# A change to a kernel

A Trainium2 kernel in Tile for eight cores. Each change is traced through the code before it is run; then its result is given, and at the end why.

## The inputs

From the reference program:

~~~python
D_MODEL = 2048
BATCH = 1
SEQ = 512
DEPTH = 2
N_MIXERS = 2
GRID_W = 64
N_META = 16
NORM_EPS = 1e-6
ATTN_HEADS = 16
ATTN_KV_HEADS = 8
ATTN_GROUP = ATTN_HEADS // ATTN_KV_HEADS
ATTN_HEAD_DIM = 128
ATTN_WIDTH = ATTN_HEADS * ATTN_HEAD_DIM
ATTN_KV_WIDTH = ATTN_KV_HEADS * ATTN_HEAD_DIM
ATTN_IN = 2 * ATTN_WIDTH + 2 * ATTN_KV_WIDTH
Q_BLOCK = 128
ROPE_THETA = 10000.0
ROPE_AXIS_DIM = ATTN_HEAD_DIM // 2
GLA_HEADS = 4
GLA_KEY_DIM = D_MODEL // 2
GLA_VALUE_DIM = D_MODEL
GLA_HEAD_K = GLA_KEY_DIM // GLA_HEADS
GLA_HEAD_V = GLA_VALUE_DIM // GLA_HEADS
GLA_GATE_RANK = 16
GLA_GATE_NORMALIZER = 16.0
GLA_CHUNK = 64
GLA_IN = 2 * GLA_KEY_DIM + 2 * GLA_VALUE_DIM + 2 * GLA_GATE_RANK
N_ATTN_LAYERS = (DEPTH + 1) // 2
N_GLA_LAYERS = DEPTH // 2
kernel_name = "hybrid_attn_gla_interleaved_encoder"
_drawn_inputs = setup_float32
def setup_float32(seed: int = 0) -> dict:
    key = jax.random.key(0)
    ks = jax.random.split(key, 13)
    f32 = jnp.float32
    nrm = lambda k, shape, scale: jax.random.normal(k, shape, f32) * scale
    return {
        "x": nrm(ks[0], (BATCH, SEQ, D_MODEL), 1.0),
        "meta_tokens": nrm(ks[1], (N_META, D_MODEL), 1.0),
        "pre_norm": 1.0 + nrm(ks[2], (DEPTH, D_MODEL), 0.02),
        "post_norm": 1.0 + nrm(ks[3], (DEPTH, D_MODEL), 0.02),
        "attn_w_in": nrm(ks[4], (N_ATTN_LAYERS, D_MODEL, ATTN_IN), D_MODEL ** -0.5),
        "attn_q_norm": 1.0 + nrm(ks[5], (N_ATTN_LAYERS, ATTN_HEAD_DIM), 0.02),
        "attn_k_norm": 1.0 + nrm(ks[6], (N_ATTN_LAYERS, ATTN_HEAD_DIM), 0.02),
        "attn_w_out": nrm(ks[7], (N_ATTN_LAYERS, ATTN_WIDTH, D_MODEL), ATTN_WIDTH ** -0.5),
        "gla_w_in": nrm(ks[8], (N_GLA_LAYERS, D_MODEL, GLA_IN), D_MODEL ** -0.5),
        "gla_gk_up": nrm(ks[9], (N_GLA_LAYERS, 2, GLA_GATE_RANK, GLA_KEY_DIM), GLA_GATE_RANK ** -0.5),
        "gla_gk_bias": nrm(ks[10], (N_GLA_LAYERS, 2, GLA_KEY_DIM), 0.1),
        "gla_o_norm": 1.0 + nrm(ks[11], (N_GLA_LAYERS, GLA_HEAD_V), 0.02),
        "gla_w_out": nrm(ks[12], (N_GLA_LAYERS, GLA_VALUE_DIM, D_MODEL), GLA_VALUE_DIM ** -0.5),
    }
def setup_float32(seed=0):
    import zlib
    import numpy as np
    out = dict(_drawn_inputs(seed))
    spreads = {}
    factors = {'attn_k_norm': 2.782, 'gla_o_norm': 4.811}
    for name, (base, spread) in spreads.items():
        noise = np.random.default_rng([zlib.crc32(name.encode()), seed]).standard_normal(out[name].shape)
        drawn = base * np.exp(spread * noise) if base else spread * noise
        out[name] = __import__('jax').numpy.asarray(drawn.astype(out[name].dtype))
    for name, factor in factors.items():
        out[name] = (out[name] * factor).astype(out[name].dtype)
    return out
def setup_inputs():
    return {k: jnp.asarray(v).astype(jnp.bfloat16) for k, v in setup_float32(0).items()}
~~~

## The kernel

This version passes the check below. Parts that the changes do not touch are left out, as marked.

~~~python
import numpy as np
import ml_dtypes
import concourse.bass as bass
from concourse import mybir
from concourse.replica_groups import get_cc_xor_peer_info
BF = mybir.dt.bfloat16
F = mybir.dt.float32
AF = mybir.ActivationFunctionType
OP = mybir.AluOpType
AX = mybir.AxisListType
GROUPS = [list(range(8))]
L = 528
EPS = 1e-6
LO = (0, 272)
WID = (272, 256)
TILES = (((16, 128, 0), (144, 128, 1), (0, 16, 4)), ((0, 128, 2), (128, 128, 3)))
OFF = (16, 144, 272, 400, 0)
def input_shard_spec():
    sh = ("core_a", "core_b", "hbm")
    return {
        "attn_w_out": (None, None, sh),
        "gla_w_out": (None, None, sh),
        "post_norm": (None, sh),
    }
def _constants():
# ... lines 26 to 44 left out
    col = np.tile(np.arange(64), 8).astype(np.float32)
# ... lines 46 to 52 left out
def kernel(tc, ins, outs):
# ... lines 54 to 62 left out
    with ExitStack() as es:
        P = es.enter_context(tc.sbuf_pool(name="persist", bufs=1))
        PS = es.enter_context(tc.psum_pool(name="psum", bufs=1))
        def big():
            return PS.tile([128, 2, 512], F, tag="big", bufs=2, name="big")
        def acc():
            return PS.tile([128, 512], F, tag="acc", bufs=2, name="acc")
        def bank(dtype=F):
            n = 512 if dtype == F else 1024
            return PS.tile([128, n], dtype, tag="bank", bufs=2, name="bank")
        def v2(ap):
            return ap.rearrange("p (a f) -> p a f", a=2)
        def half(t):
            return t[:, :, 0:264]
        pid = nc.sync.partition_id()
        hd = pid // 2
        rowsc = P.tile([42, 128], BF, name="rowsc")
        nc.scalar.dma_start(out=rowsc[0:32, :], in_=ins["pre_norm"].rearrange("a (k p) -> (a k) p", p=128))
        cfirst = P.tile([128, 384], BF, name="cfirst")
# ... lines 82 to 86 left out
        xt = P.tile([128, 4, 2048], BF, name="xt", tag="xt")
        xm = P.tile([16, 2048], BF, name="xm", tag="xm")
        W0 = P.tile([128, 16, 384], BF, name="W0", tag="W")
        W0b = P.tile([128, 16, 384], BF, name="W0b", tag="Wk")
# ... lines 91 to 93 left out
        crest = P.tile([128, 2208], BF, name="crest")
# ... lines 95 to 112 left out
        xo = P.tile([128, 4, 256], BF, name="xo")
        xom = P.tile([16, 256], BF, name="xom")
        nc.sync.dma_start(out=xo[:], in_=x_v[:, :, bass.ds(pid * 256, 256)])
        nc.sync.dma_start(out=xom[:], in_=meta_d[:, bass.ds(pid * 256, 256)])
        WO0 = P.tile([128, 16, 256], BF, name="WO0", tag="WO")
        nc.sync.dma_start(out=WO0[:], in_=wo0_d.rearrange("(k p) n -> p k n", p=128))
        w1_v = w1_d.rearrange("(k p) n -> p k n", p=128)
        WV = P.tile([128, 16, 288], BF, name="WV", tag="WV")
        nc.sync.dma_start(out=WV[:, :, 0:256], in_=w1_v[:, :, bass.ds(pid * 256 + 2048, 256)])
        nc.sync.dma_start(out=WV[:, :, 256:288], in_=w1_v[:, :, 6144:6176])
        U = P.tile([33, 512], BF, name="U")
# ... lines 124 to 127 left out
        wpb = P.tile([128, 256], BF, name="wpb")
        nc.sync.dma_start(out=wpb[:], in_=ins["post_norm"][1:2, :].to_broadcast([128, 256]))
        WQ = P.tile([128, 16, 512], BF, name="WQ", tag="xt")
# ... lines 131 to 133 left out
        WO1t = P.tile([128, 6144], BF, name="WO1", tag="W")
        WO1 = WO1t[:, 0:4096].rearrange("p (k n) -> p k n", k=16)
        GR = WO1t[:, 4096:6144].bitcast(F).rearrange("p (x j f) -> p x j f", x=2, j=2)
# ... lines 137 to 139 left out
        LNEXP = "natural_log_exp_and_others"
        nc.scalar.preload_act_table_set(LNEXP)
        epsc = P.tile([128, 1], F, name="epsc")
        nc.gpsimd.memset(epsc[:], EPS)
        cols = P.tile([128, 42], F, name="cols")
# ... lines 145 to 147 left out
        YG = [P.tile([128, 2, 8, WID[x]], BF, name=f"YG{x}", tag=f"YG{x}") for x in range(2)]
        nt = (3, 2)
        SSG = [P.tile([128, 8, nt[x]], F, name=f"SSG{x}") for x in range(2)]
        S1G = [P.tile([128, 8, nt[x]], F, name=f"S1G{x}") for x in range(2)]
        esA = ExitStack()
        A = esA.enter_context(tc.sbuf_pool(name="attn", bufs=1))
        h0 = P.tile([128, 16, L], BF, name="h0", tag="h")
        hs = P.tile([128, 16, L], BF, name="hs", tag="hs")
        ssx = A.tile([128, 5, 4], F, name="ssx")
# ... lines 157 to 159 left out
        junk = A.tile([128, 512], BF, name="junk")
# ... lines 161 to 181 left out
        cq = A.tile([128, L], BF, name="cq")
        ck = A.tile([128, L], BF, name="ck")
        nc.gpsimd.tensor_scalar(out=ck[:], in0=cosT, scalar1=cols[:, 33:34], scalar2=None, op0=OP.mult)
        nc.gpsimd.tensor_scalar(out=cq[:], in0=cosT, scalar1=cols[:, 32:33], scalar2=None, op0=OP.mult)
        swq = A.tile([128, 128], BF, name="swq")
        swk = A.tile([128, 128], BF, name="swk")
        nc.vector.tensor_scalar(out=swk[:], in0=swap, scalar1=cols[:, 33:34], scalar2=None, op0=OP.mult)
        nc.vector.tensor_scalar(out=swq[:], in0=swap, scalar1=cols[:, 32:33], scalar2=None, op0=OP.mult)
        vx = A.tile([128, 5], F, name="vx")
        nc.vector.tensor_reduce(out=vx[:], in_=ssx[:], axis=AX.X, op=OP.add)
        nc.vector.tensor_scalar(out=vx[:], in0=vx[:], scalar1=1.0 / 2048, scalar2=EPS, op0=OP.mult, op1=OP.add)
        lx = A.tile([128, 5], F, name="lx")
        nc.scalar.activation(out=lx[:], in_=vx[:], func=AF.Ln)
        rx = A.tile([128, 5], F, name="rx")
        nc.scalar.activation(out=rx[:], in_=lx[:], func=AF.Exp, scale=-0.5)
        rx2 = A.tile([128, 5], F, name="rx2")
        nc.vector.tensor_scalar(out=rx2[:], in0=rx[:], scalar1=0.5, scalar2=None, op0=OP.mult)
        rxb = A.tile([128, 5], BF, name="rxb")
        nc.vector.tensor_copy(out=rxb[:], in_=rx[:])
        ev = A.tile([128, 5], BF, name="ev")
        nc.vector.tensor_scalar(out=ev[:], in0=vx[:], scalar1=128.0 * EPS, scalar2=None, op0=OP.mult)
        def bcast_rows(dst, colsb, accumulate=False):
            for t, lo, hi, a in ((4, 0, 16, 0), (0, 0, 128, 0), (1, 0, 120, 0), (1, 120, 128, 1), (2, 0, 128, 1), (3, 0, 128, 1)):
                base = OFF[t] - a * 264
                n = 16 if t == 4 else 128
                first = t == 4 or lo == 120
                nc.tensor.matmul(dst[:, a, base + lo:base + hi], colsb[0:n, t:t + 1].to_broadcast([n, 128]), ident[0:n, lo:hi],
                                 start=first or not accumulate, stop=not accumulate, skip_group_check=accumulate)
        TA = esA.enter_context(tc.sbuf_pool(name="attn_temps", bufs=2))
        def rope_in(ps, i):
            raw = A.tile([128, L], BF, name=f"raw{i}")
            sq = A.tile([128, L], BF, name=f"sq{i}")
            for a in range(2):
                c = slice(a * 264, (a + 1) * 264)
                nc.scalar.activation(out=raw[:, c], in_=ps[a][:, 0:264], func=AF.Copy)
                nc.vector.tensor_tensor(out=sq[:, c], in0=raw[:, c], in1=raw[:, c], op=OP.mult)
            return raw, sq
        def rope(raw, sq, ctab, sw, dst):
            ms = big()
            bcast_rows(ms, ev, accumulate=True)
            for a in range(2):
                nc.tensor.matmul(ms[:, a, 0:264], ones, sq[:, a * 264:(a + 1) * 264], start=False, stop=True, skip_group_check=True)
            lg = TA.tile([128, L], F, name="lg")
            nc.scalar.activation(out=v2(lg[:]), in_=half(ms), func=AF.Ln, scale=1.0 / 128)
            nc.scalar.activation(out=lg[:], in_=lg[:], func=AF.Exp, scale=-0.5)
            sp = big()
            for a in range(2):
                nc.tensor.matmul(sp[:, a, 0:264], sw[:], raw[:, a * 264:(a + 1) * 264], start=True, stop=True)
            t1 = TA.tile([128, L], F, name="t1")
            nc.gpsimd.tensor_tensor(out=t1[:], in0=raw[:], in1=ctab[:], op=OP.mult)
            t2 = TA.tile([128, L], F, name="t2")
# ... lines 233 to 235 left out
        kT = A.tile([128, L], BF, name="kT")
        q0T = A.tile([128, L], BF, name="q0T")
        q1T = A.tile([128, L], BF, name="q1T")
# ... lines 239 to 244 left out
        def proj(col0, x):
            ps = acc()
            for k in range(16):
                nc.tensor.matmul(ps[:, 0:WID[x]], W0b[:, k, col0:col0 + 128], h0[:, k, LO[x]:LO[x] + WID[x]], start=(k == 0), stop=(k == 15))
            return ps[:, 0:WID[x]]
        vT = A.tile([128, L], BF, name="vT")
# ... lines 251 to 256 left out
        V0 = A.tile([128, 5, 128], BF, name="V0")
# ... lines 258 to 262 left out
        rxB = A.tile([128, L], F, name="rxB")
        nc.scalar.activation(out=v2(rxB[:]), in_=half(prb), func=AF.Copy)
        sg = [[A.tile([128, WID[x]], BF, name=f"sg{x}{h}") for h in range(2)] for x in range(2)]
        def gates(x):
            w, cs = WID[x], slice(LO[x], LO[x] + WID[x])
            for h in range(2):
                gr = TA.tile([128, 272], F, name="gr")
                th = TA.tile([128, 272], BF, name="th")
                nc.vector.tensor_tensor(out=gr[:, 0:w], in0=proj(128 + h * 128, x), in1=rxB[:, cs], op=OP.mult)
                tanh = nc.scalar.activation(out=th[:, 0:w], in_=gr[:, 0:w], func=AF.Tanh, scale=0.5)
                nc.vector.scalar_tensor_tensor(out=sg[x][h][:], in0=th[:, 0:w], scalar=1.0, in1=gr[:, 0:w], op0=OP.add, op1=OP.mult)
            return tanh
        SC = 128.0 ** -0.5
        PT = [A.tile([128, 5, L], BF, name=f"PT{h}") for h in range(2)]
        qT = (q0T, q1T)
        def rowmax(lhsT, n, dst):
            sc = big()
            for a in range(2):
                nc.tensor.matmul(sc[0:n, a, 0:264], lhsT, kT[:, a * 264:(a + 1) * 264], start=True, stop=True)
            nc.vector.tensor_reduce(out=dst, in_=sc[0:n, :, 0:264], axis=AX.XY, op=OP.max)
        ug = [A.tile([128, 2 * WID[x]], BF, name=f"ug{x}") for x in range(2)]
        def weights(x):
            w, cs = WID[x], slice(LO[x], LO[x] + WID[x])
            for h in range(2):
                md = A.tile([128, w], BF, name=f"md{x}{h}")
                if x == 0:
                    nc.gpsimd.memset(md[:, 0:16], 0.0)
                for i, (lo, n, t) in enumerate(TILES[x]):
                    mx = TA.tile([128, 1], F, name="mx", bufs=4)
                    rowmax(qT[h][:, OFF[t]:OFF[t] + n], n, mx[0:n, :])
                    nc.vector.tensor_scalar(out=md[0:n, lo:lo + n], in0=nident[0:n, 0:n], scalar1=mx[0:n, :], scalar2=None, op0=OP.mult)
                for sts in ((0, 1), (2, 3), (4,)):
                    p = big()
                    ns = 16 if sts[0] == 4 else 128
                    for a, st in enumerate(sts):
                        nc.tensor.matmul(p[0:ns, a, 0:w], kT[:, OFF[st]:OFF[st] + ns], qT[h][:, cs], start=True, stop=False)
                        nc.tensor.matmul(p[0:ns, a, 0:w], ones[:, 0:ns], md[:], start=False, stop=True)
                    nc.scalar.activation(out=PT[h][0:ns, sts[0]:sts[-1] + 1, cs], in_=p[0:ns, 0:len(sts), 0:w], func=AF.Exp, scale=SC)
        def pv_part(x):
            w, cs = WID[x], slice(LO[x], LO[x] + WID[x])
            for h in range(2):
# ... lines 304 to 308 left out
                rs = A.tile([128, nt[x]], F, name=f"rs{x}{h}")
# ... lines 310 to 313 left out
                hi = A.tile([128, nt[x]], BF, name=f"hi{x}{h}")
                nc.vector.tensor_copy(out=hi[:], in_=rs[:])
                lw = A.tile([128, nt[x]], BF, name=f"lw{x}{h}")
# ... lines 317 to 321 left out
                gs = TA.tile([128, 272], F, name="gs")
# ... lines 323 to 328 left out
        def colsum(dst, sq, x):
            for i, (lo, n, t) in enumerate(TILES[x]):
                for j in range(2):
                    nc.tensor.matmul(dst[0:n, i:i + 1], sq[:, j, lo:lo + n], ones[:, 0:1], start=(j == 0), stop=(j == 1))
        def stat_cols(sq, x, name):
            pool_ = P
            ssb = bank()
            colsum(ssb, sq, x)
            ss = pool_.tile([128, nt[x]], F, name=f"{name}{x}")
            if x == 0:
                nc.vector.memset(ss[:], 0.0)
                nc.vector.tensor_copy(out=ss[0:16, 2:3], in_=ssb[0:16, 2:3])
            nc.vector.tensor_copy(out=ss[:, 0:2], in_=ssb[:, 0:2])
            return ss
        def rstd_cols(src, dst, dim, name):
            l = P.tile(list(dst.shape), F, name="rl" + name)
            nc.scalar.activation(out=l[:], in_=src[:], func=AF.Ln, scale=1.0 / dim, bias=epsc[:])
            return nc.scalar.activation(out=dst[:], in_=l[:], func=AF.Exp, scale=-0.5)
        ahead = {}
        def gathered_rstd(G, x, name):
            tot = P.tile([128, nt[x]], F, name=f"tot{name}{x}")
            red = nc.vector.tensor_reduce(out=tot[:], in_=G[:].rearrange("p r t -> p t r"), axis=AX.X, op=OP.add)
            r = P.tile([128, nt[x]], F, name=f"r{name}{x}")
            rstd = rstd_cols(tot, r, 2048, f"{name}{x}")
            rb = P.tile([128, nt[x]], BF, name=f"rb{name}{x}")
# ... lines 354 to 357 left out
            rB = P.tile([128, WID[x]], BF, name=f"rB{name}{x}")
# ... lines 359 to 362 left out
        OG = [A.tile([128, 8, 2 * WID[x]], BF, name=f"OG{x}") for x in range(2)]
        yw = [P.tile([128, 2, WID[x]], BF, name=f"yw{x}") for x in range(2)]
        xoT = P.tile([128, 2, L], BF, name="xoT", tag="xoT")
        wps = P.tile([128, 2], F, name="wps")
        ys = [P.tile([128, 2 * WID[x]], BF, name=f"ys{x}") for x in range(2)]
        sqy = [P.tile([128, 2, WID[x]], BF, name=f"sqy{x}") for x in range(2)]
        def wout0_mm(x, j):
            w, py = WID[x], acc()
            for r in range(8):
                for h in range(2):
                    nc.tensor.matmul(py[:, 0:w], WO0[:, 2 * r + h, j * 128:(j + 1) * 128], OG[x][:, r, h * w:(h + 1) * w],
                                     start=(r == 0 and h == 0), stop=(r == 7 and h == 1))
            return py
        def wout0_out(x, j, py):
            w = WID[x]
            nc.vector.tensor_scalar(out=ys[x][:, j * w:(j + 1) * w], in0=py[:, 0:w], scalar1=wps[:, j:j + 1], scalar2=None, op0=OP.mult)
            nc.scalar.activation(out=sqy[x][:, j, :], in_=py[:, 0:w], func=AF.Square)
        def wout0_res(x, py):
            for j in range(2):
                nc.scalar.activation(out=yw[x][:, j, :], in_=py[j][:, 0:WID[x]], func=AF.Copy, scale=cols[:, 34 + j:35 + j])
        AG = "R p f -> S p R f"
        shared = [t[:] for t in (*OG, *SSG)] + [YG[x][:, j] for x in range(2) for j in range(2)]
# ... lines 385 to 401 left out
            def send_y(x, j):
                w = WID[x]
                cc.remote_dma_broadcast_einops(YG[x][:, j], ys[x][:, j * w:(j + 1) * w], remote_sem=sem[f"y{x}{j}"], repeat=AG)
            def send_s(x):
                ss = stat_cols(sqy[x], x, "ss")
                cc.remote_dma_broadcast_einops(SSG[x][:], ss[:], remote_sem=sem[f"s{x}"], repeat=AG)
# ... lines 408 to 433 left out
        KQ = [P.tile([128, 8, WID[x] + 256], BF, name=f"KQ{x}", tag=("Wk", "WO")[x]) for x in range(2)]
        with tc.collective(replica_groups=GROUPS, shared_outs=[t[:] for t in (*KQ, *S1G)], sems=4) as cc:
            sem = dict(zip(("t0", "t1", "k0", "k1"), cc.sems))
            esA.close()
            B = es.enter_context(tc.sbuf_pool(name="gla", bufs=1, reuse_waits="tile"))
            h1o = [B.tile([128, 2, WID[x]], BF, name=f"h1o{x}") for x in range(2)]
            sq1 = [B.tile([128, 2, WID[x]], BF, name=f"sq1{x}") for x in range(2)]
            V1 = B.tile([128, 5, 256], BF, name="V1")
            lrs = B.tile([128, 5, 32], BF, name="lrs")
            lrr = B.tile([128, 5, 32], F, name="lrr")
            r1B2 = [B.tile([128, WID[x]], F, name=f"r1B2{x}") for x in range(2)]
            lrT = B.tile([33, L], BF, name="lrT")
            g = B.tile([128, 5, 512], BF, name="g")
            T = es.enter_context(tc.sbuf_pool(name="temps", bufs=2, reuse_waits="tile"))
            h1 = P.tile([128, 16, L], BF, name="h1", tag="h")
            sgw = [B.tile([128, 2, 256], BF, name=f"sgw{x}") for x in range(2)]
            wo2 = B.tile([128, 4], F, name="wo2")
            nc.vector.tensor_scalar(out=wo2[:], in0=cols[:, 38:42], scalar1=0.5, scalar2=None, op0=OP.mult)
            nc.gpsimd.memset(lrT[32:33, :], 1.0)
            def own(x, rB):
                w = WID[x]
                for j in range(2):
                    tm = T.tile([128, 272], F, name="tmo")
                    nc.vector.tensor_tensor(out=tm[:, 0:w], in0=yw[x][:, j, :], in1=rB[:], op=OP.mult)
                    nc.vector.tensor_tensor(out=h1o[x][:, j, :], in0=tm[:, 0:w], in1=xoT[:, j, LO[x]:LO[x] + w], op=OP.add)
                nc.scalar.activation(out=sq1[x][:], in_=h1o[x][:], func=AF.Square)
                return stat_cols(sq1[x], x, "s1")
            def make_h1(x, rB, eng, r):
                w = WID[x]
                tm = T.tile([128, 2, 272], BF, name="tm" + eng.__class__.__name__)
                eng.tensor_tensor(out=tm[:, :, 0:w], in0=YG[x][:, :, r, :], in1=rB[:].unsqueeze(1).to_broadcast([128, 2, w]), op=OP.mult)
                return eng.tensor_tensor(out=h1[:, 2 * r:2 * r + 2, LO[x]:LO[x] + w], in0=tm[:, :, 0:w], in1=hs[:, 2 * r:2 * r + 2, LO[x]:LO[x] + w], op=OP.add)
            POOL_RS = (6, 7)
            def front(x, rs):
                return [make_h1(x, rpB[x], nc.vector, r) for r in rs if r not in POOL_RS]
            def front_pool(x):
                for r in POOL_RS:
                    make_h1(x, rpB[x], nc.gpsimd, r)
            def values(x):
                vt = [acc(), acc()]
                for k in range(16):
                    for i, (lo, n, t) in enumerate(TILES[x][0:2]):
                        nc.tensor.matmul(vt[i][:, 0:288], h1[:, k, OFF[t]:OFF[t] + n], WV[:, k, :], start=(k == 0), stop=(k == 15))
                return vt
            def values_1(vt, ks):
                with after(turn):
                    for k in ks:
                        for i, (lo, n, t) in enumerate(TILES[1]):
                            turn[0] = nc.tensor.matmul(vt[i][:, 0:288], h1[:, k, OFF[t]:OFF[t] + n], WV[:, k, :], start=(k == 0), stop=(k == 15))
            def meta_values():
                vt = bank()
                for k in range(16):
                    nc.tensor.matmul(vt[0:16, 0:288], h1[:, k, 0:16], WV[:, k, :], start=(k == 0), stop=(k == 15))
                return vt
            def value_evac(x, vt):
                for i, (lo, n, t) in enumerate(TILES[x]):
                    nc.vector.tensor_copy(out=lrr[0:n, t, :], in_=vt[i][0:n, 256:288])
                for i, (lo, n, t) in enumerate(TILES[x]):
                    nc.scalar.activation(out=V1[0:n, t, :], in_=vt[i][0:n, 0:256], func=AF.Copy)
            def proj_kq(x):
                w = WID[x]
                pb = big()
                ps = [pb[:, 0], pb[:, 1]]
                for a, c, lo in ((0, 128, LO[x]), (1, 0, LO[x] + w - 256)):
                    for k in range(16):
                        mm = nc.tensor.matmul(ps[a][:, 0:LO[x] + w - lo], WQ[:, k, c:c + 128], h1[:, k, lo:LO[x] + w], start=(k == 0), stop=(k == 15))
                return ps, mm
            kqs = [B.tile([128, WID[x] + 256], BF, name=f"kqs{x}") for x in range(2)]
            sent = [None, None]
            def send_kq(x, ps):
                w = WID[x]
                nc.vector.tensor_tensor(out=kqs[x][:, 0:w], in0=ps[0][:, 0:w], in1=r1B2[x][:], op=OP.mult)
                sent[x] = nc.vector.tensor_tensor(out=kqs[x][:, w:w + 256], in0=ps[1][:, 0:256], in1=r1B[x][:, w - 256:w], op=OP.mult)
                cc.remote_dma_broadcast_einops(KQ[x][:], kqs[x][:], remote_sem=sem[f"k{x}"], repeat=AG)
            turn, vl, al = [None], [None], [None]
            gps = [None, None]
            def after(last):
                return nullcontext() if last[0] is None else tc.issue_after(last[0].ins)
            def dv(fn_, **kw):
                with after(vl):
                    vl[0] = getattr(nc.vector, fn_)(**kw)
            def ac(**kw):
                with after(al):
                    al[0] = nc.scalar.activation(**kw)
            todo = [(x, d, k) for x in (1, 0) for d in range(2) for k in range(16)]
            def fill(n):
                with tc.issue_after(turn[0].ins):
                    for _ in range(n):
                        x, d, k = todo.pop(0)
                        if gps[x] is None:
                            gps[x] = acc()
                        c0, c1 = LO[x] + WID[x] - 256, LO[x] + WID[x]
                        turn[0] = nc.tensor.matmul(gps[x][:, d * 256:(d + 1) * 256], WQ[:, k, 256 + d * 128:256 + (d + 1) * 128], h1[:, k, c0:c1],
                                                   start=(k == 0), stop=(k == 15))
            def gate_in(x):
                w = WID[x]
                dv("tensor_tensor", out=GR[:, x], in0=v2(gps[x][:]), in1=r1B[x][:, w - 256:w].unsqueeze(1).to_broadcast([128, 2, 256]), op=OP.mult)
            def stats(x):
                r1[x], r1B[x] = gathered_rstd(S1G[x], x, "n")
                if x == 0:
                    square_rows(x)
            def square_rows(x):
                nc.vector.scalar_tensor_tensor(out=r1B2[x][:], in0=r1B[x][:], scalar=1.0 / 16, in1=r1B[x][:], op0=OP.mult, op1=OP.mult)
            gate_stt = []
            def gates_in(x):
                for i, (lo, n, t) in enumerate(TILES[x]):
                    nc.vector.tensor_scalar(out=lrs[0:n, t, :], in0=lrr[0:n, t, :], scalar1=r1[x][0:n, i:i + 1], scalar2=None, op0=OP.mult)
                tl = bank(BF)
                for i, (lo, n, t) in enumerate(TILES[x]):
                    turn[0] = nc.tensor.transpose(tl[0:32, lo:lo + n], lrs[0:n, t, :], ident[0:n, 0:n])
                return nc.vector.tensor_copy(out=lrT[0:32, LO[x]:LO[x] + WID[x]], in_=tl[0:32, 0:WID[x]])
            def gates_z(x):
                zz = big()
                zs = [zz[:, i] for i in range(2)]
                if x == 0:
                    zs.append(bank())
                for i, (lo, n, t) in enumerate(TILES[x]):
                    w = 256 if t == 4 else 512
                    turn[0] = nc.tensor.matmul(zs[i][0:n, 0:w], lrT[:, OFF[t]:OFF[t] + n], U[:, 0:w], start=True, stop=True)
                return zs
            def gates_out(x, zs, i, ab, part):
                lo, n, t = TILES[x][i]
                w = 256 if t == 4 else 512
                a = ab[0:n, 0:w]
                if "a" in part:
                    ac(out=a, in_=zs[i][0:n, 0:w], func=AF.Abs)
                if "e" in part:
                    ac(out=a, in_=a, func=AF.Exp, scale=-1.0)
                if "l" in part:
                    ac(out=a, in_=a, func=AF.Ln, bias=1.0)
                    gate_stt.append(nc.vector.scalar_tensor_tensor(out=g[0:n, t, 0:w], in0=zs[i][0:n, 0:w], scalar=0.0, in1=a, op0=OP.min, op1=OP.subtract))
            def abuf():
                return T.tile([128, 512], F, name="ab", bufs=3)
            def block_sums(x, m):
                b = big()
                with tc.issue_after(turn[0].ins):
                    for e in range(2):
                        for d in range(2):
                            for i in range(2):
                                turn[0] = nc.tensor.matmul(b[:, e, d * 256 + i * 128:d * 256 + (i + 1) * 128],
                                                           g[:, 2 * x + i, e * 256 + d * 128:e * 256 + (d + 1) * 128], m[e], start=True, stop=True)
                return b
            EX = [[B.tile([128, 2, 512], BF, name=f"ex{i}") for i in range(4)], None]
            GS = 1.0 / 16
            def decay(x, i, b, sign=1.0):
                ac(out=EX[x][i][:], in_=b[:], func=AF.Exp, scale=sign * GS)
            front_pool(0)
            front(0, (0, 1))
# ... lines 582 to 601 left out
            h1t = B.tile([128, 4, 256], BF, name="h1t")
# ... lines 603 to 646 left out
            def kq_1(n):
                with after(turn):
                    for a, c, k in [kq_todo.pop(0) for _ in range(n)]:
                        turn[0] = nc.tensor.matmul(pkq1[a][:, 0:256], WQ[:, k, c:c + 128], h1[:, k, LO[1]:LO[1] + 256], start=(k == 0), stop=(k == 15))
# ... lines 651 to 671 left out
        UGs = [P.tile([128, 2, 8, 256], BF, name=f"UG{x}", tag=f"YG{x}") for x in range(2)]
        UG = [UGs[t // 2][:, t % 2] for t in range(4)]
        SOG = [B.tile([128, 8, 2], F, name=f"SOG{x}") for x in range(2)]
        H1G = P.tile([128, 8, 4, 256], BF, name="H1G", tag="hs")
        SYG = [B.tile([128, 8, 1], F, name=f"SYG{t}") for t in range(4)]
# ... lines 677 to 679 left out
        def own_head(x, lo, n):
            return KQ[x][:, bass.ds(hd_v * 2, 2), lo:lo + n]
        qd = B.tile([128, 2, 2, 512], BF, name="qd")
        qp = B.tile([128, 2, 2, 512], BF, name="qp")
        ki = B.tile([128, 2, 2, 512], BF, name="ki")
        ke = B.tile([128, 2, 2, 512], BF, name="ke")
        DB = B.tile([128, 2, 2, 4], F, name="DB")
        kem = B.tile([128, 2, 16], BF, name="kem")
        def blk(tile_, e, d, n, lo=0, w=128):
            c = d * 256 + (n % 2) * 128 + lo
            return tile_[:, n // 2, e, c:c + w]
        def dd(ap):
            return ap.rearrange("p (d c) -> p d c", d=2)
        EXB = P.tile([128, 4, 2, 512], BF, name="EXB", tag="WV")
        EX[1] = [EXB[:, i] for i in range(4)]
        def entry_decays(x):
            b = block_sums(x, full)
            for e in range(2):
                last = 127 if e == 0 else 0
                ac(out=DB[:, x, e, :], in_=b[:, e, :].rearrange("p (m s) -> p m s", m=4)[:, :, last], func=AF.Exp, scale=GS)
            decay(x, 1, b)
        def chunk_decays(x):
            b = block_sums(x, tri)
            decay(x, 2, b, -1.0)
            decay(x, 3, b)
        hd_p = nc.gpsimd.partition_id() // 2
        def decayed(dst, x, i, lo, pool_=False):
            if pool_:
                src = KQ[x][:, bass.ds(hd_p * 2, 2), lo:lo + 256].unsqueeze(1).to_broadcast([128, 2, 2, 256])
                nc.gpsimd.tensor_tensor(out=dst[:, x].rearrange("p e (d c) -> p e d c", d=2), in0=src, in1=EX[x][i][:].rearrange("p e (d c) -> p e d c", d=2), op=OP.mult)
                return
            src = own_head(x, lo, 256).unsqueeze(1).to_broadcast([128, 2, 2, 256])
            dv("tensor_tensor", out=dst[:, x].rearrange("p e (d c) -> p e d c", d=2), in0=src, in1=EX[x][i][:].rearrange("p e (d c) -> p e d c", d=2), op=OP.mult)
        ST = B.tile([128, 2, 4, 2, 256], BF, name="ST")
        keT = {}
        KT = P.tile([128, 2, 512], BF, name="KT", tag="xoT")
        def step_keys(steps, slot):
            tk = bank(BF)
            with after(turn):
                for i, (e, n) in enumerate(steps):
                    for d in range(2):
                        turn[0] = nc.tensor.transpose(tk[:, i * 256 + d * 128:i * 256 + (d + 1) * 128], blk(ke, e, d, n), ident)
                    keT[e, n] = KT[:, slot, i * 256:(i + 1) * 256]
            dv("tensor_copy", out=KT[:, slot, :], in_=tk[:, 0:512])
        us = {}
        def step_mm(e, n):
            u = us[e, n] = bank()
            with after(turn):
                for d in range(2):
                    turn[0] = nc.tensor.matmul(u[:, d * 256:(d + 1) * 256], keT[e, n][:, d * 128:(d + 1) * 128], V1[:, n, :], start=True, stop=True)
        def step_add(e, n):
            nxt = n + 1 if e == 0 else n - 1
            u = us[e, n]
            if e == 1 and n == 3:
                ac(out=ST[:, 1, nxt, :, :], in_=v2(u[:]), func=AF.Copy)
            else:
                for d in range(2):
                    dv("scalar_tensor_tensor", out=ST[:, e, nxt, d, :], in0=ST[:, e, n, d, :], scalar=DB[:, n // 2, e, d * 2 + n % 2:d * 2 + n % 2 + 1],
                       in1=u[:, d * 256:(d + 1) * 256], op0=OP.mult, op1=OP.add)
        ths = {}
        def gate(x):
            ths[x] = T.tile([128, 2, 256], BF, name="th1", tag="sqo")
            ac(out=ths[x][:], in_=GR[:, x], func=AF.Tanh, scale=0.5)
        def gate_out(x):
            dv("scalar_tensor_tensor", out=sgw[x][:], in0=ths[x][:], scalar=1.0, in1=GR[:, x], op0=OP.add, op1=OP.mult)
# ... lines 745 to 758 left out
        def masked(x, sc):
            pm = B.tile([128, 2, 256], BF, name=f"pm{x}", tag=f"sq1{x}")
            dv("tensor_tensor", out=pm[:], in0=sc[:, :, 0:256], in1=mask2.unsqueeze(1).to_broadcast([128, 2, 256]), op=OP.mult)
            return pm
        def outputs(n, pm):
            ot = bank() if n == 3 else acc()
            with after(turn):
                for j in range(2):
                    js = slice(j * 128, (j + 1) * 128)
                    o = ot[:, js]
                    nc.tensor.matmul(o, V1[:, n, js], pm[:, n % 2, 0:128], start=True, stop=False)
                    nc.tensor.matmul(o, V1[:, n, js], pm[:, n % 2, 128:256], start=False, stop=False)
                    terms = [(0, d) for d in range(2)] + ([(1, d) for d in range(2)] if n < 3 else [])
                    for i, (e, d) in enumerate(terms):
                        turn[0] = nc.tensor.matmul(o, ST[:, e, n, d, js], blk(qp, e, d, n), start=False, stop=(i == len(terms) - 1))
            return ot[:, 0:256].rearrange("p (j t) -> p j t", j=2)
        sqo = {}
        uo = B.tile([128, 4, 256], BF, name="uo")
        def send_out(n, oc):
            x, i = n // 2, n % 2
            dv("tensor_tensor", out=uo[:, n].rearrange("p (j t) -> p j t", j=2), in0=oc, in1=sgw[x][:, :, i * 128:(i + 1) * 128], op=OP.mult)
            cu.remote_dma_broadcast_einops(UG[n], uo[:, n], remote_sem=cu.sems[n], repeat=AG)
            sqo[n] = T.tile([128, 2, 128], BF, name=f"sqo{i}", tag="tmo")
            ac(out=sqo[n][:], in_=oc, func=AF.Square)
        def out_sums(x):
            ssb = bank()
            with after(turn):
                for i in range(2):
                    for j in range(2):
                        turn[0] = nc.tensor.matmul(ssb[:, i:i + 1], sqo[2 * x + i][:, j, :], ones[:, 0:1], start=(j == 0), stop=(j == 1))
            return ssb
        def send_sums(x, ssb):
            so = B.tile([128, 2], F, name=f"so{x}")
            dv("tensor_copy", out=so[:], in_=ssb[:, 0:2])
            cu.remote_dma_broadcast_einops(SOG[x][:], so[:], remote_sem=cu.sems[4 + x], repeat=AG)
        vl[0] = gate_stt[2]
        decayed(ke, 0, 0, WID[0] - 256)
        bm = bank()
        with after(turn):
            for d in range(2):
                turn[0] = nc.tensor.matmul(bm[:, d * 16:d * 16 + 16], g[0:16, 4, d * 128:(d + 1) * 128], maskB[0:16, 0:16], start=True, stop=True)
        em = B.tile([128, 2, 16], BF, name="em")
        ac(out=em[:], in_=v2(bm[:, 0:32]), func=AF.Exp, scale=GS)
        with after(al):
            nc.scalar.preload_act_table_set("exp_and_others")
        dv("tensor_tensor", out=kem[:], in0=own_head(0, 0, 16), in1=em[:], op=OP.mult)
        fill(12)
        entry_decays(0)
        decayed(qp, 0, 1, WID[0], True)
        step_keys(((0, 0), (0, 1)), 0)
        fill(3)
        tkm = bank(BF)
        with after(turn):
            for d in range(2):
                turn[0] = nc.tensor.transpose(tkm[0:16, d * 128:(d + 1) * 128], kem[:, d, :], ident)
        kemT = B.tile([16, 256], BF, name="kemT")
        dv("tensor_copy", out=kemT[:], in_=tkm[0:16, 0:256])
        fill(4)
        u = bank()
        with after(turn):
            for d in range(2):
                turn[0] = nc.tensor.matmul(u[:, d * 256:(d + 1) * 256], kemT[:, d * 128:(d + 1) * 128], V1[0:16, 4, :], start=True, stop=True)
        ac(out=ST[:, 0, 0, :, :], in_=v2(u[:]), func=AF.Copy)
        decay(1, 0, block_sums(1, rest))
        step_mm(0, 0)
        fill(8)
        step_add(0, 0)
        step_mm(0, 1)
        decayed(ke, 1, 0, WID[1] - 256)
        entry_decays(1)
        decayed(qp, 1, 1, WID[1], True)
        step_add(0, 1)
        fill(8)
        chunk_decays(1)
        gate_in(1)
        fill(4)
        step_keys(((1, 3), (0, 2)), 1)
        step_keys(((1, 2), (1, 1)), 0)
        fill(6)
        step_mm(0, 2)
        step_mm(1, 3)
        step_add(1, 3)
        gate(1)
        decayed(ki, 1, 2, WID[1] - 256)
        step_add(0, 2)
        chunk_decays(0)
        decayed(qd, 0, 3, WID[0], True)
        decayed(qd, 1, 3, WID[1])
        fill(4)
        step_mm(1, 2)
        step_add(1, 2)
        sc = scores(1)
        pm1 = masked(1, sc)
        gate_out(1)
        decayed(ki, 0, 2, WID[0] - 256)
        fill(5)
        step_mm(1, 1)
        ch.wait_inc(ch.sems[0], 16, acquire=[H1G[:]])
        esH.close()
        YFs = [P.tile([128, 2, 8, 256], BF, name=f"YF{x}", tag=("Wk", "WO")[x]) for x in range(2)]
        YF = [YFs[t // 2][:, t % 2] for t in range(4)]
        esU = ExitStack()
        cu = esU.enter_context(tc.collective(replica_groups=GROUPS, shared_outs=UG + YF + [t[:] for t in (*SOG, *SYG)], sems=14))
        ot2 = outputs(2, pm1)
        send_out(2, ot2)
        ot3 = outputs(3, pm1)
        step_add(1, 1)
        send_out(3, ot3)
        fill(len(todo))
        gate_in(0)
        gate(0)
        with after(al):
            nc.scalar.preload_act_table_set(LNEXP)
        pm0 = masked(0, scores(0))
        gate_out(0)
        send_sums(1, out_sums(1))
        ot0 = outputs(0, pm0)
        send_out(0, ot0)
        ot1 = outputs(1, pm0)
        send_out(1, ot1)
        def residual(t, dst):
            with after(turn):
                for c in range(2):
                    turn[0] = nc.tensor.matmul(dst[c], ident, H1G[:, 2 * c:2 * c + 2, t, :], start=True, stop=False)
            return dst
        pa = big()
        res = {2: residual(2, [pa[:, 0], pa[:, 1]])}
        for n in (2, 3):
            cu.wait_inc(cu.sems[n], 16, acquire=[UG[n]])
        cu.wait_inc(cu.sems[5], 16, acquire=[SOG[1][:]])
        ssy = [B.tile([128, 1], F, name=f"ssy{t}") for t in range(4)]
        ysb = B.tile([128, 4, 256], BF, name="ysb")
        yy = P.tile([128, 4, 256], F, name="yy", tag="h")
        OT = P.tile([128, 4, 2048], BF, name="OT", tag="xt")
        ro = [B.tile([128, 4, 2], F, name=f"ro{x}") for x in range(2)]
        DG = [B.tile([128, 128], BF, name=f"DG{t}") for t in range(4)]
        ps = [None] * 4
        def alloc(t):
            if t:
                b = [bank(), bank()] if t == 3 else [acc(), acc()]
                ps[t] = [b[h // 2][:, (h % 2) * 256:(h % 2 + 1) * 256] for h in range(4)]
            else:
                b = big()
                ps[t] = [b[:, h // 2, (h % 2) * 256:(h % 2 + 1) * 256] for h in range(4)]
        def project(t):
            i = t % 2
            with after(turn):
                for h in range(4):
                    for k in range(4 * h, 4 * h + 4):
                        j = k % 2
                        turn[0] = nc.tensor.matmul(ps[t][h], UG[t][:, k // 2, j * 128:(j + 1) * 128], WO1[:, k, :], start=(k == 4 * h), stop=(k == 4 * h + 3))
        def head_scales(x):
            toto = B.tile([128, 4, 2], F, name=f"toto{x}")
            sog = SOG[x][:].rearrange("p (h i) t -> p h i t", i=2)
            dv("tensor_tensor", out=toto[:], in0=sog[:, :, 0, :], in1=sog[:, :, 1, :], op=OP.add)
            with after(al):
                al[0] = rstd_cols(toto, ro[x], 512, f"o{x}")
        def first_head(t):
            ac(out=yy[:, t, :], in_=ps[t][0], func=AF.Copy, scale=ro[t // 2][:, 0, t % 2:t % 2 + 1])
        alloc(2)
        project(2)
        head_scales(1)
        send_sums(0, out_sums(0))
        alloc(3)
        project(3)
        first_head(2)
        first_head(3)
        for n in (0, 1):
            cu.wait_inc(cu.sems[n], 16, acquire=[UG[n]])
        cu.wait_inc(cu.sems[4], 16, acquire=[SOG[0][:]])
        def add_head(t, h):
            x, i = t // 2, t % 2
            y = yy[:, t, :]
            dv("scalar_tensor_tensor", out=y, in0=ps[t][h], scalar=ro[x][:, h, i:i + 1], in1=y, op0=OP.mult, op1=OP.add)
        def weigh(t):
            if t >= 2:
                nc.gpsimd.tensor_tensor(out=ysb[:, t, :], in0=yy[:, t, :], in1=wpb[:], op=OP.mult)
            else:
                dv("tensor_tensor", out=ysb[:, t, :], in0=yy[:, t, :], in1=wpb[:], op=OP.mult)
        def squares(t):
            jk = T.tile([128, 256], BF, name="jk", tag="keT")
            ac(out=jk[:], in_=yy[:, t, :], func=AF.Square, accum_out=ssy[t][:])
        def send(t):
            cu.remote_dma_broadcast_einops(SYG[t][:], ssy[t][:], remote_sem=cu.sems[6 + t], repeat=AG)
            cu.remote_dma_broadcast_einops(YF[t], ysb[:, t, :], remote_sem=cu.sems[10 + t], repeat=AG)
        def arrive(t):
            cu.wait_inc(cu.sems[6 + t], 16, acquire=[SYG[t][:]])
            cu.wait_inc(cu.sems[10 + t], 16, acquire=[YF[t]])
        ry = [B.tile([128, 1], F, name=f"ry{t}") for t in range(4)]
        def scale(t, diag=True):
            toty = B.tile([128, 1], F, name=f"toty{t}")
            dv("tensor_reduce", out=toty[:], in_=SYG[t][:].rearrange("p r o -> p o r"), axis=AX.X, op=OP.add)
            with after(al):
                al[0] = rstd_cols(toty, ry[t], 2048, f"y{t}")
            if diag:
                ac(out=DG[t][:], in_=ident, func=AF.Copy, scale=ry[t][:])
        def scaled(t, cs):
            with after(turn):
                for c in cs:
                    turn[0] = nc.tensor.matmul(res[t][c], DG[t][:], YF[t][:, 2 * c:2 * c + 2, :], start=False, stop=True)
        def evac(t, cs):
            for c in cs:
                ac(out=OT[:, t, c * 512:(c + 1) * 512], in_=res[t][c], func=AF.Copy)
        def direct(t, cs):
            for c in cs:
                dv("scalar_tensor_tensor", out=OT[:, t, c * 512:(c + 1) * 512].rearrange("p (r f) -> p r f", r=2),
                   in0=YF[t][:, 2 * c:2 * c + 2, :], scalar=ry[t][:], in1=H1G[:, 2 * c:2 * c + 2, t, :], op0=OP.mult, op1=OP.add)
        def store(t, lo, hi):
            nc.sync.dma_start(out=out_d[t * 128:(t + 1) * 128, lo * 512:hi * 512], in_=OT[:, t, lo * 512:hi * 512])
        def more(t, cs, dst):
            with after(turn):
                for c, d in zip(cs, dst):
                    res[t][c] = d
                    turn[0] = nc.tensor.matmul(d, ident, H1G[:, 2 * c:2 * c + 2, t, :], start=True, stop=False)
        def two():
            p = big()
            return [p[:, 0], p[:, 1]]
        for t in (0, 1, 3):
            res[t] = {}
        res[2] = dict(enumerate(res[2]))
        for t in (2, 3):
            for h in (1, 2, 3):
                add_head(t, h)
            squares(t)
            weigh(t)
            send(t)
        head_scales(0)
        alloc(0)
        project(0)
        alloc(1)
        project(1)
        arrive(2)
        first_head(0)
        scale(2)
        first_head(1)
        add_head(0, 1)
        add_head(0, 2)
        add_head(1, 1)
        add_head(0, 3)
        squares(0)
        add_head(1, 2)
        weigh(0)
        send(0)
        add_head(1, 3)
        scaled(2, (0, 1))
        evac(2, (0,))
        squares(1)
        weigh(1)
        arrive(3)
        send(1)
        more(2, (2, 3), two())
        scaled(2, (2, 3))
        scale(3, False)
        evac(2, (1, 2, 3))
        store(2, 0, 4)
        direct(3, (0, 1))
        arrive(0)
        arrive(1)
        esU.close()
        more(0, (0, 1), [bank()[:], bank()[:]])
        scale(0)
        scaled(0, (0, 1))
        direct(3, (2, 3))
        store(3, 0, 4)
        more(1, (0, 1), [acc()[:], acc()[:]])
        scale(1)
        scaled(1, (0, 1))
        direct(0, (2, 3))
        evac(0, (0, 1))
        store(0, 0, 4)
        direct(1, (2, 3))
        evac(1, (0, 1))
        store(1, 2, 4)
        store(1, 0, 2)
~~~

## The check

Each version is built for the chip and then run in the instruction-level simulator with its race detector on. The run must end, and the outputs must be finite and agree with the reference within bounds. A version can fail by a data race, a semaphore race, a deadlock, NaN or inf, wrong values, a read of memory that it has not written, or a refusal by the build. The simulator fills memory that was never written with NaN and refuses most reads of bytes that still belong to an earlier tile. Tile gives a tile its slot at its first write; tiles of one tag take their slots in the order in which the code first writes them, while other ready work may be reordered; a deadlock over slots is found when the kernel is built.

## Change 1, to the kernel above

~~~diff
--- before.py
+++ after.py
@@ -988,44 +988,44 @@
         alloc(1)
         project(1)
         arrive(2)
+        arrive(3)
         first_head(0)
         scale(2)
-        first_head(1)
         add_head(0, 1)
         add_head(0, 2)
-        add_head(1, 1)
+        first_head(1)
         add_head(0, 3)
+        scale(3, False)
         squares(0)
-        add_head(1, 2)
         weigh(0)
         send(0)
-        add_head(1, 3)
         scaled(2, (0, 1))
         evac(2, (0,))
+        add_head(1, 1)
+        add_head(1, 2)
+        more(2, (2, 3), two())
+        scaled(2, (2, 3))
+        evac(2, (1,))
+        add_head(1, 3)
         squares(1)
         weigh(1)
-        arrive(3)
         send(1)
-        more(2, (2, 3), two())
-        scaled(2, (2, 3))
-        scale(3, False)
-        evac(2, (1, 2, 3))
+        evac(2, (2, 3))
         store(2, 0, 4)
-        direct(3, (0, 1))
+        direct(3, (0, 1, 2, 3))
+        store(3, 0, 4)
         arrive(0)
         arrive(1)
         esU.close()
         more(0, (0, 1), [bank()[:], bank()[:]])
         scale(0)
         scaled(0, (0, 1))
-        direct(3, (2, 3))
-        store(3, 0, 4)
         more(1, (0, 1), [acc()[:], acc()[:]])
-        scale(1)
-        scaled(1, (0, 1))
         direct(0, (2, 3))
         evac(0, (0, 1))
         store(0, 0, 4)
+        scale(1)
+        scaled(1, (0, 1))
         direct(1, (2, 3))
         evac(1, (0, 1))
         store(1, 2, 4)
~~~

### Trace

1. Hunk, in order.
 - `arrive(3)` moves up to follow `arrive(2)`: `cu.sems[9]`, `cu.sems[13]`, `SYG[3]`, `YF[3]`.
 - `first_head(1)` and `add_head(1,1..3)` move later: `yy[:,1,:]`, the two "acc" banks of `ps[1]`.
 - `scale(3, False)` moves ahead of `squares(0)`: `toty3`, `ry[3]`.
 - `more(2,(2,3),two())` and its `scaled` move ahead of `add_head(1,3)`: tag "big".
 - `evac(2,(1,2,3))` splits into `(1,)` and `(2,3)`.
 - `direct(3, ...)` becomes one call, with its store, ahead of `arrive(0)`.
 - `scale(1)`, `scaled(1,(0,1))` move after `store(0,0,4)`.
 No new tile name, shape or operand appears, so space does not grow.

2. Can the early `arrive(3)` hang eight cores? It waits for 16 on sems[6+3]=9 and sems[10+3]=13. The increments come from `send(3)`, in the loop `for t in (2, 3)`, which stands before `head_scales(0)` and so before both arrivals. `send(3)` needs `squares(3)` and `weigh(3)`, fed by `ps[3]` and `ro[1]`; nothing there reads slot 0, slot 1 or a buffer that an `arrive` call acquires. On every core send(3) therefore needs no arrive(3). Now `send(0)` may lie behind arrive(3), through the DVE order reduce(3), then `weigh(0)`. The chain is send(3) on all cores, arrive(3), send(0), send(1), arrive(0), arrive(1): acyclic.

3. Semaphores: t=2 uses 8 and 12, t=3 uses 9 and 13, t=0 uses 6 and 10, t=1 uses 7 and 11. Each has one send and one wait, and the move adds no second wait. No different increment can meet arrive(3). The waits for 0 and 1 still precede `esU.close()`.

4. Does `scale(3, False)` read filled bytes? Its reduce reads `SYG[3]`, acquired by arrive(3) earlier. It writes `ry[3]`; `DG[3]` is skipped and never read, because slot 3 goes only through `direct`. `direct(3,(0,1,2,3))` reads `YF[3]`, `ry[3]` and `H1G[:, 2c:2c+2, 3, :]`, the last acquired at `ch.wait_inc`. c=0 covers OT columns 0–511, c=3 covers 1536–2047, so `store(3,0,4)` is full.

5. Slot 1 accumulation: `first_head(1)` writes `yy[:,1,:]`, then add_head(1,1), (1,2), (1,3), `squares(1)`, `weigh(1)`, `send(1)`, in that code order. first_head(1) moved later but is still before add_head(1,1). Slot 0 runs first_head, h=1, 2, 3, squares, weigh, send. `ro[0]` comes from `head_scales(0)` before both. The sums are unchanged. The `jk` tiles keep the order 2, 3, 0, 1.

6. Tag "big", two slots: `pa` (residual 2) and `ps[0]`. `two()` is next. Which slot can it take? `ps[0]` is last read by `add_head(0,3)`, which precedes it in code and needs no result of it. Should it get pa's slot instead, that needs `evac(2,(0,))` and `evac(2,(1,))`, the second now written after `scaled(2,(2,3))`. Does evac(2,1) depend on the later matmuls? It reads `res[2][1]`= pa[:,1], finished by `scaled(2,(0,1))`, and its ACT predecessor in the chain is evac(2,0). Neither waits for the new big tile, so no cycle exists by either slot.

7. Tag "acc": `ps[1]` holds both slots, one until add_head(1,1), the other until add_head(1,3). `more(1, ..., [acc, acc])` comes after that. Tag "bank": `ps[3]` was last read in the loop over (2,3), before `more(0)` takes the two banks. Neither tag's order of first writes changes.

8. Accumulation and banks: `more` writes each c with start=True into its own 512-float bank; `scaled` then adds with start=False. With two(), c=2 and c=3 occupy separate banks, so one start clears no other open group; the Trainium skill puts the cleared region at one 2 KiB bank by quadrants. ACT reading ps[1][0] beside DVE on ps[0][2] is a different bank; where ACT and DVE share a bank, the Tile dependencies order them.

9. Chain at the tail: PE runs scaled(0), more(1), scaled(1). `evac(0,(0,1))` needs scaled(0); scale(1) on ACT follows evac(0); `DG[1]` feeds scaled(1). direct(0,(2,3)) has `ry[0]` from scale(0); direct(1,(2,3)) has `ry[1]` from scale(1), still earlier. No backward edge arises.

10. Store 2: evac c=0, c=1, then c=2, 3 all precede `store(2,0,4)`. Columns 0–2047 are written, `evac(2,(1,))` after its scaled. Complete.

11. Weighing: the riskiest new access is scale(3)'s read of `SYG[3]` before send(0); the line closing it is `cu.wait_inc(cu.sems[6 + t], 16, acquire=[SYG[t][:]])`, with send(3) earlier on every core. The change is a reordering whose reads all keep their writers. The forecast is a pass, with residual doubt in scheduling of slots and waits.

Verdict before the run: it passes the check (chance of passing: 90 in 100).

### Result

The version passed the check.

## Why change 1 passed

A near version failed with a data race:

~~~text
concourse.bass_interp.WorkerRaceCondition: Worker process crashed during simulation: 1 (exit code 1), 3 (exit code 1), 6 (exit code 1)
Worker 1 raised bass_rust.RaceCondition: Multi-core race on SYG3_1533: prior op issued by core 0, current op issued by core 0 (detected on core 0)
READ(SYG3_1533) without proper synchronization with prior op WRITE(SYG3_1533) that updates collective_0_88 to 34, but this READ only waited on collective_0_88 >= 32.
[cut]
~~~

From that version to this one:

~~~diff
--- before.py
+++ after.py
@@ -989,4 +989,5 @@
         project(1)
         arrive(2)
+        arrive(3)
         first_head(0)
         scale(2)
@@ -1009,5 +1010,4 @@
         squares(1)
         weigh(1)
-        arrive(3)
         send(1)
         evac(2, (2, 3))
~~~

The easiest place to break is `scale(3, False)`, now ahead of `squares(0)`: its `tensor_reduce` reads `SYG[3][:]`, which the eight cores push. A settled fact of the tools decides: `cu.wait_inc` here executes nothing itself and makes this core's later accesses of the acquired buffers wait for the count. So `arrive(3)`, with `acquire=[SYG[t][:]]`, must be written before that reduce. It stands directly after `arrive(2)`, so it is.

The near version has `arrive(3)` after `weigh(1)`, below `scale(3, False)`. There the reduce carried no wait for this broadcast. The message fits: the READ of SYG3 waited only for 32, while the prior WRITE raises the count to 34, one sender's 2. The 32 is likely a total left from earlier use of that semaphore; the message does not say. `direct(3, ...)` still followed `arrive(3)` there, so the blamed buffer is the sums, not `YF[3]`. In the original kernel `arrive(3)` also preceded `scale(3, False)`.

The early position makes no cycle: `send(3)` is issued in the loop `for t in (2, 3)`, before any `arrive` call, and needs none of them; the peers' `UG[3]` and `SOG[1]` that it does need are sent earlier and do not depend on the reduce.

On a chip. No chip run of this version is shown, and a pass in the simulator leaves that open.

The trace in hindsight. Steps 4 and 11 decided it: they found the `SYG[3]` read and the acquire that closes it, which is the place the near version broke.

Step 2, "It waits for 16", is false of `arrive(3)`: the call executes nothing; the reduce and `direct(3, ...)` wait, for a gain of 16 (8 senders times 2). Its acyclic chain still holds.

Step 6, "the second now written after `scaled(2,(2,3))`", is true but not a change: the original `evac(2, (1, 2, 3))` also followed that call.

The pass settles the doubt in step 11 about slots and waits, for the simulator. The send that fills `H1G`, which step 4 takes as given from the printed `ch.wait_inc`, stands in left-out lines that the change does not touch.

To carry over. When a reader of a broadcast destination is moved earlier, check that the `wait_inc` acquiring that exact buffer is written before it, and that the matching send on every core does not depend on that reader.
